# A change to a kernel

A Trainium2 kernel in raw Bass. Each change is traced through the code before it is run; then its result is given, and at the end why.

## The inputs

From the reference program:

~~~python
D_MODEL = 1024
BATCH = 1
SEQ = 512
DEPTH = 2
GRID_W = 64
CTX_LEN = 256
BRANCH_W = D_MODEL // 2
N_BRANCH = 3
M_HEADS = 4
M_DV = BRANCH_W // M_HEADS
M_DQK = M_DV // 2
M_CHUNK = 128
M_INIT = -1e30
POOL_GROUPS = 4
POOL_GC = BRANCH_W // POOL_GROUPS
POOL_WINDOWS = (2, 4, 8, 16)
NA_HEADS = 8
NA_DH = BRANCH_W // NA_HEADS
NA_KH = 8
NA_KW = 16
N_EXPERTS = 16
EXPERT_FF = D_MODEL
EC_FACTOR = 2
ROPE_BASE = 10000.0
RMS_EPS = 1e-6
N_MOD = 6
SPLIT_SIZES = (M_HEADS * M_DQK, M_HEADS * M_DQK, M_HEADS * M_DV, M_HEADS * M_DV, 4 * M_HEADS,
               POOL_GROUPS * POOL_GC, NA_HEADS * NA_DH, NA_HEADS * NA_DH, NA_HEADS * NA_DH,
               N_BRANCH * D_MODEL)
PROJ_W = sum(SPLIT_SIZES)
kernel_name = 'hybrid_mlstm_pool_natten_ecmoe_dit'
_drawn_inputs = setup_inputs
def setup_inputs(seed: int = 0) -> dict:
    key = jax.random.key(seed)
    ks = jax.random.split(key, 20)
    f32 = jnp.float32
    def nrm(k, shape, scale):
        return jax.random.normal(k, shape, f32) * scale
    D = D_MODEL
    lin = jnp.linspace(3.0, 6.0, M_HEADS, dtype=f32)
    gb_base = jnp.zeros((4, M_HEADS), f32).at[1].set(lin).at[3].set(lin)
    return {
        'x': nrm(ks[0], (BATCH, SEQ, D), 1.0),
        'c': nrm(ks[1], (BATCH, D), 1.0),
        'ctx': nrm(ks[2], (BATCH, CTX_LEN, D), 1.0),
        'c_ctx': nrm(ks[3], (D,), 1.0),
        'norm_gain': 1.0 + nrm(ks[4], (DEPTH, 4, D), 0.05),
        'ada_w': nrm(ks[5], (DEPTH, D, N_MOD * D), 0.5 * D ** -0.5),
        'ada_b': nrm(ks[6], (DEPTH, N_MOD * D), 0.02),
        'w_in': nrm(ks[7], (DEPTH, D, PROJ_W), D ** -0.5),
        'mlstm_gate_bias': gb_base[None] + nrm(ks[8], (DEPTH, 4, M_HEADS), 0.1),
        'pool_w': nrm(ks[9], (DEPTH, POOL_GROUPS, POOL_GC, POOL_GC), POOL_GC ** -0.5),
        'pool_scale': 1.0 + nrm(ks[10], (DEPTH, BRANCH_W), 0.1),
        'na_rpb': nrm(ks[11], (DEPTH, NA_HEADS, 2 * NA_KH - 1, 2 * NA_KW - 1), 0.1),
        'w_branch': nrm(ks[12], (DEPTH, N_BRANCH, BRANCH_W, D), BRANCH_W ** -0.5),
        'w_out': nrm(ks[13], (DEPTH, D, D), D ** -0.5),
        'router_w': nrm(ks[14], (DEPTH, D, N_EXPERTS), D ** -0.5),
        'w_gate': nrm(ks[15], (DEPTH, N_EXPERTS, D, EXPERT_FF), D ** -0.5),
        'w_up': nrm(ks[16], (DEPTH, N_EXPERTS, D, EXPERT_FF), D ** -0.5),
        'w_down': nrm(ks[17], (DEPTH, N_EXPERTS, EXPERT_FF, D), EXPERT_FF ** -0.5),
    }
def setup_inputs(seed=0):
    import zlib
    import numpy as np
    out = dict(_drawn_inputs(seed))
    spreads = {}
    factors = {'na_rpb': 3.789}
    for name, (base, spread) in spreads.items():
        noise = np.random.default_rng([zlib.crc32(name.encode()), seed]).standard_normal(out[name].shape)
        drawn = base * np.exp(spread * noise) if base else spread * noise
        out[name] = __import__('jax').numpy.asarray(drawn.astype(out[name].dtype))
    for name, factor in factors.items():
        out[name] = (out[name] * factor).astype(out[name].dtype)
    return out
~~~

## The kernel

This version passes the check below. Parts that the changes do not touch are left out, as marked.

~~~python
import concourse.bass as bass
from concourse import mybir
from contextlib import ExitStack
F32 = mybir.dt.float32
F32R = mybir.dt.float32r
U32 = mybir.dt.uint32
ALU = mybir.AluOpType
ACT = mybir.ActivationFunctionType
AX = mybir.AxisListType
D, S, CTX, DEPTH = 1024, 512, 256, 2
TOK = S + CTX
P = 128
# ... lines 13 to 30 left out
CI, CU, CL, CMF, CMB, CNM, CED, CCOS, CSIN, CSEL = 0, 128, 256, 384, 512, 640, 768, 832, 1088, 1344
# ... lines 32 to 64 left out
def build(nc, A, out):
    ctx = ExitStack()
    with ctx:
# ... lines 68 to 70 left out
        def sem(name):
            if name not in made:
                made[name] = ctx.enter_context(nc.semaphore(name))
            return made[name]
# ... lines 75 to 84 left out
        zone = sb("zone", ZW)
# ... lines 86 to 100 left out
        def cut(area, off, pattern=None, width=None, parts=P, **k):
            ap = area[0:parts, off:off + width]
            return ap.rearrange(pattern, **k) if pattern else ap
# ... lines 104 to 119 left out
        ident = cst[:, CI:CI + P]
# ... lines 121 to 209 left out
        yjunk = cut(zone, 8192, None, 1024)
        xst = [cut(zone, at_, None, 1024) for at_ in (11264, 14336)]
        xT = [cut(zone, at_, "p (k t) -> p k t", 1024, k=KD) for at_ in (7168, 21504)]
        lg4 = [cut(zone, 22528 + P * i, None, P) for i in range(2)]
        xn = cut(zone, 12288, "p (t d) -> p t d", 6144, t=NT)
        junk = cut(zone, 24600, None, 1024)
        affT = cut(zone, 24740, None, S, parts=128)
        tv = cut(zone, 25500, None, 16, parts=128)
        ti = cut(zone, 25600, None, 16, parts=128).bitcast(U32)
        top_v = cut(zone, 25520, None, 64, parts=2 * NE)
        tif = cut(zone, 25680, None, 96, parts=2 * NE)
        idx_f = cut(zone, 25780, None, NE)
        gidx = cut(zone, 25800, None, NE + 2).bitcast(U32)
        icur = cut(zone, 25820, None, 1).bitcast(U32)
        twide = cut(zone, 26100, "p (x g n) -> p x g n", 512, parts=2 * NE, x=2, g=2)
        gval = cut(zone, 25822, "p (g e) -> p g e", 2 * NE, g=2)
        sidx = cut(zone, 25854, "p (g e) -> p g e", 2 * NE, g=2).bitcast(U32)
        gcur = cut(zone, 25886, None, 2)
        iprev = cut(zone, 25888, None, 2).bitcast(U32)
        aexp = cut(zone, 25900, "p (t e) -> p t e", NT * NE, t=NT)
        asum, arec = cut(zone, 26000, None, NT), cut(zone, 26010, None, NT)
        xe = cut(zone, 18432, None, 1024)
        gained_last = [cut(zone, 4096 * i, None, 1024) for i in range(2)]
        gained = [cut(zone, 19456 + 1024 * i, None, 1024) for i in range(2)]
        xeT = cut(zone, 19456, "p (k c) -> p k c", 768, k=KD)
# ... lines 235 to 241 stand in the diff
        idxf, idx1 = cut(zone, 26620, None, NE), cut(zone, 26640, None, 1)
        HOT_BANKS = ((4, 5), (7, 6))
        LAST_PS = (2, 3, 0, 1)
        HELD = ((3, ((zone, 29744, 3), (x_raw, 4096, 1))), (5, ((x_raw, 5120, 1), (zone, 16384, 2), (zone, 27928, 1))))
        PS = [ctx.enter_context(nc.psum_tensor(f"ps{i}", [P, 1024], F32)) for i in range(4)]
        def bank(j):
            return PS[j // 2][:, (j % 2) * 512:(j % 2) * 512 + 512]
        v_dram = [dram(f"v_dram{l}", (S, BW)) for l in range(DEPTH)]
        xn_dram = [dram(f"xn_dram{l}", (TOK, D)) for l in range(DEPTH)]
        x_dram = [dram(f"x_dram{l}", (S, D)) for l in range(DEPTH)]
        moe_dram = [dram("moe_lat", (S, D)), dram("moe_ctx", (CTX, D))]
        mod_dram = dram("mod_dram", (2, D, 2))
        g_dram = [dram(f"g_dram{l}", (D, 2)) for l in range(DEPTH)]
        u_dram = [dram(f"u_dram{l}", (64, P)) for l in range(DEPTH)]
        units, filled = {}, [0] * 6
        def add(key, src, slot, pat, **k):
            filled[slot] += 1
            units[key] = (src, slot, filled[slot], pat, k)
        w_in, ada, wbr, wout = A["w_in"], A["ada_w"], A["w_branch"], A["w_out"]
        def kn512(w, c):
            return w[:, c:c + 512].rearrange("(k p) n -> p k n", p=P)
        def ada_rows2(l, j):
            g, u = j // 4, j % 4
            return ada[l][256 * u:256 * u + 256, 2048 * g:2048 * g + 2048].rearrange("(k p) n -> p k n", p=P)
        ORDER = ((("ada", 0), 0), (("ada", 1), 1), (("ada", 2), 2), (("ada", 3), 3), (("qk", 0), 1), (("qk", 1), 2), (("v", 0), 0),
# ... lines 267 to 292 left out
        SPLITS = [(name, half) for name in ("qk", "v", "o", "kn", "qn", "vn", "pu") for half in HALVES.get(name, (0, 1))] \
            + [(name, q) for q in range(12) for name in ("bg", "wb")]
        NSP = len(SPLITS)
        PER = dict(half=7, h_hi=8, x_back=80, hss=1, hroot=1, m_nd=12, m_qcs=12, logit=6, wa_hi=7, wa_lo=7, x_new=6, x_T=6, xT_a=6, xT_d=6, xst=6, rstx=6, route=6, lg4=6, n3_ss=6, x_tile=6, xn_out=48, pu=4, pw_in=16, rope=4,
                   qk_tr=6, qkT=6, m_s=12, m_qc=12, m_sd=12, m_num=12,
                   m_um=12, m_D=12, m_kv=10, m_vw=10, m_C=10, m_hs=6, mg_mm=24, mg_sg=24, mg_free=24,
                   mg_added=15, unit_done=96, br_hi=16, br_lo=12, gsil=16, hid=17, hid_T=16, hidL=16, icur=17, iprev=16, ig_free=17, xe_T=17, xeT=17, y_T=16,
                   yfm=32, ytm=17, xe_in=288, y_added=512, proj=12, proj_out=12, np=14, np_out=14, oproj=6,
                   osig=6, hfin=6, mT=6, mtr=6, tab_in=256, a_bm=16, a_s=48, a_exp=48, a_max=48, a_tr=48, a_rec=24,
                   a_pT0=24, a_pT1=24, a_pv=24, a_B=12, a_fin=12, pup=4, pin=4, pmap=4, y=6, yss=12)
        def w_ready(s):
            return sem(f"w_ready{s}")
        released = {}
        def n1_dve(l, what, n):
            return 18 * l + {"rstd": n + n // 2 + 1, "xn": n + n // 2 + 2, "scale": 10, "low": 11 + n}[what]
        WA_ORDER = (0, 1, None, 2, 3, 4, 5)
        def wa(l, t):
            return PER["wa_lo"] * l + WA_ORDER.index(t) + 1
        def nt(l):
            return NT if l == 0 else LT
        def TW(l):
            return P * nt(l)
        def streams(l):
            return [(0, 0, S)] + ([(1, S, CTX)] if l == 0 else [])
        def br_hi(b):
            return br_up[:, b] if b < 2 else br_lo[:, 0]
# ... lines 319 to 325 stand in the diff
        GATE_PE = ("gsel", "gsum", "gT", "gbc", "uT")
        GATE_DVE = ("fabs", "lf", "ga", "cm", "gexp", "uS")
        END_PE = ("h_used", "crow_mm", "afftr", "grow0", "grow1", "toptr")
        END_DVE = ("scale2", "acc7", "asub", "aff", "affT", "top", "icur0")
        END_ACT = ("aexp", "growS1")
        def end_pe(l, name):
            return len(END_PE) * l + END_PE.index(name) + 1
        def end_dve(l, name):
            return len(END_DVE) * l + END_DVE.index(name) + 1
        def end_act(l, name):
            return len(END_ACT) * l + END_ACT.index(name) + 1
        def gate_pe(l, name):
            return len(GATE_PE) * l + GATE_PE.index(name) + 1
        def gate_dve(l, name):
            return len(GATE_DVE) * l + GATE_DVE.index(name) + 1
        QK_BANKS, V_BANKS = (0, 1, 2, 3, 4, 5), (6, 0, 1, 2, 3, 4)
        def first_visit(r, c):
            return (FW.index(c) < BWD.index(c)) == (r == 0)
        def scan_outputs(l):
            return [(r, (FW, BWD)[r][st]) for st in range(6) for r in range(2) if (FW, BWD)[r][st] < nt(l)]
        def att_steps(l):
            st = [("L", hg, b, 2 * hg + i) for hg in range(2) for b in range(NB) for i in range(2)]
            if l == 0:
                st += [("C", hg, b, 2 * hg + i) for hg in range(2) for b in range(CT) for i in range(2)]
            return st
# ... lines 351 to 354 left out
        def _(pe):
            mm, tr = nc.tensor.matmul, nc.tensor.transpose
# ... lines 357 to 366 left out
            def rows3(dst, k, kk, t, w, start, stop, n0=0):
                for n, (a, b) in enumerate(((hi_r, w[0]), (hi_r, w[1]), (lo_r, w[0]))):
                    i = mm(dst[:, n0:512], a[:, k, t * P:(t + 1) * P], b[:, kk, n0:512], start=start and n == 0,
                           stop=stop and n == 2)
                return i
            def cols3(dst, k, kk, f, t0, tw, w, start, stop):
                for n, (a, b) in enumerate(((hi_r, w[0]), (hi_r, w[1]), (lo_r, w[0]))):
                    i = mm(dst[:, t0:t0 + tw], b[:, kk, f * P:(f + 1) * P], a[:, k, t0:t0 + tw],
                           start=start and n == 0, stop=stop and n == 2)
                return i
            def ada_unit(l, j, b):
                w = unit((l, "ada", l, j)).rearrange("p (k n) -> p k n", k=2)
                for kk in range(2):
                    k = 2 * (j % 4) + kk
                    for q in range(4):
                        i = mm(bank(b)[32 * q:32 * q + 32, :], csil[:, k, :], w[:, kk, 512 * q:512 * q + 512],
# ... lines 383 to 385 left out
            def ada_columns(l, g, b):
                pe.wait_ge(sem("ada_rows"), 3 * l + g + 1)
                for j in range(4):
                    i = tr(bank(b)[:, j * P:(j + 1) * P], modr[g][:, j, :], ident)
# ... lines 390 to 392 left out
            for l in range(DEPTH):
                first = l == 0
                if first:
                    pe.wait_ge(sem("stage_in"), 80 * DEPTH)
                    for j in range(DEPTH):
                        i = tr(bank(0)[:, j * P:j * P + NP_ROWS], stage[j][0:NP_ROWS, :], ident[0:NP_ROWS, 0:NP_ROWS])
                    i.then_inc(sem("stage_T"), 1)
                    pe.wait_ge(sem("csil"), 1)
                def early_columns(tiles=range(NT)):
                    for t in tiles:
# ... lines 403 to 406 left out
                        for k in range(3):
                            i = tr(PS[k][:, t * P:(t + 1) * P], xn[:, t, k * P:(k + 1) * P], ident)
# ... lines 409 to 419 left out
                for k in range(3, KD):
# ... lines 421 to 424 left out
                    for t in range(NT):
                        i = tr(PS[k % 4][:, t * P:(t + 1) * P], xn[:, t, k * P:(k + 1) * P], ident)
                    i.then_inc(sem("n1_T"), 1)
                def gate_weights():
                    pe.wait_ge(sem("gw_in"), 48 * (l + 1))
                    for n, (src, k) in enumerate([(src, k) for src in (hi_r, lo_r) for k in range(KD)]):
                        q = k % 4
                        for _, t0, tw in both():
                            i = mm(PS[3][32 * q:32 * q + 32, t0:t0 + tw], gw[:, k, :], src[:, k, t0:t0 + tw].bitcast(F32),
                                   start=(n < 4), stop=(n >= 12), skip_group_check=True)
                    i.then_inc(sem("narrow"), 1)
                b7 = bank(7)
                def select_gates():
                    pe.wait_ge(sem("part"), l + 1)
                    for r in range(2):
                        for st in range(6):
                            c = (FW, BWD)[r][st]
                            i = mm(b7[:, r * 48 + st * 8:r * 48 + st * 8 + 8], part[:, c * P:(c + 1) * P],
                                   cst[:, CSEL + 8 * r:CSEL + 8 * r + 8], start=True, stop=True)
                    i.then_inc(sem("gate_pe"), 1)
                def gate_sums():
                    pe.wait_ge(sem("gate_dve"), gate_dve(l, "lf"))
                    mm(b7[:, 96:120], tri_f, lf[:, 0, 0:24], start=True, stop=True)
                    mm(b7[:, 120:144], tri_b, lf[:, 1, 0:24], start=True, stop=True)
                    mm(b7[:, 144:192], ones[:, :], lf[:, :, 0:24], start=True, stop=True).then_inc(sem("gate_pe"), 1)
                def gate_rows():
                    pe.wait_ge(sem("gate_dve"), gate_dve(l, "ga"))
                    tr(b7[0:64, 192:320], ga.rearrange("p r c -> p (r c)"), ident).then_inc(sem("gate_pe"), 1)
                def maxima_back():
                    pe.wait_ge(sem("gate_dve"), gate_dve(l, "cm"))
                    mm(b7[:, 320:384], amx[0:64, 0:1].to_broadcast([64, P]), ident[0:64, 0:64], start=True, stop=True)
                    tr(b7[:, 384:448], cm, ident[0:64, 0:64]).then_inc(sem("gate_pe"), 1)
                def u_rows():
                    pe.wait_ge(sem("gate_dve"), gate_dve(l, "gexp"))
                    tr(b7[0:64, 192:320], ucol.rearrange("p r c -> p (r c)"), ident).then_inc(sem("gate_pe"), 1)
                def qk_turn(j):
# ... lines 461 to 469 left out
                    for x in range(0 if c < nt(l) else 2, 4):
                        i = tr(bank((5, 7)[j % 2])[:, x * P:(x + 1) * P], qk_tm[:, c, x * P:(x + 1) * P], ident)
# ... lines 472 to 508 left out
                def pair_scores(u):
# ... lines 510 to 512 left out
                    for h in range(MH):
                        q0 = 64 * (h % 2)
                        i = mm(bank(4 + h % 2)[:, (h // 2) * P:(h // 2 + 1) * P], kT[q0:q0 + 64, h // 2, c * P:(c + 1) * P],
                               qT[q0:q0 + 64, h // 2, c * P:(c + 1) * P], start=True, stop=True)
                    i.then_inc(sem("m_s"), 1)
                def state_terms(n):
# ... lines 519 to 525 left out
                    for h in range(MH):
                        q0 = 64 * (h % 2)
                        i = mm(bank(2 + h % 2)[:, (h // 2) * 129:(h // 2) * 129 + 129],
# ... lines 529 to 535 left out
                for n in range(12):
                    st, r = n // 2, n % 2
                    c = (FW, BWD)[r][st]
                    if st < 5:
# ... lines 540 to 542 left out
                        for h in range(MH):
                            q0 = 64 * (h % 2)
                            i = mm(bank(6)[q0:q0 + 64, (h // 2) * 129:(h // 2) * 129 + 129],
                                   qk_tm[:, c, 256 + h * 64:256 + h * 64 + 64], vws[n % 2][:, h, :], start=True, stop=True)
                        i.then_inc(sem("m_kv"), 1)
                    if n in steps_out:
# ... lines 549 to 555 left out
                        for h in range(MH):
                            i = mm(bank(h % 2)[:, (h // 2) * 129:(h // 2) * 129 + 129], sdT[u % 2][:, h * P:(h + 1) * P],
# ... lines 558 to 565 left out
                def head_cols(t):
# ... lines 567 to 569 left out
                    for j in range(KB):
                        i = tr(bank(4 + t % 2)[:, j * P:(j + 1) * P], hfin[t % 2][:, j * P:(j + 1) * P], ident)
# ... lines 572 to 625 left out
                def scores(n):
# ... lines 627 to 629 left out
                    for part in ((0, 1) if kind == "L" else (1,)):
                        for q in range(2):
                            q0 = 64 * q
                            sp_ = bank(2 * (n % 2) + q)
                            if part == 0:
                                mm(sp_[:, 0:256], qnL[q0:q0 + 64, f, b, :],
                                   knT[q0:q0 + 64, f, 0:S].rearrange("p (j c) -> p j c", c=GW)[:, :, KSTART[b]:KSTART[b] + KC],
                                   start=True, stop=True)
                            else:
                                qs = qnL[q0:q0 + 64, f, b, :] if kind == "L" else qnC[q0:q0 + 64, f, b * P:(b + 1) * P]
                                mm(sp_[:, 256:512], qs, knT[q0:q0 + 64, f, S:TOK], start=True, stop=True)\
                                    .then_inc(sem("a_s"), 1)
                def turn(n):
                    pe.wait_ge(sem("a_exp"), l * PER["a_exp"] + 2 * n + 2)
                    for q in range(2):
                        if n:
                            pe.wait_ge(sem(f"a_pT{q}"), l * PER[f"a_pT{q}"] + n)
                        for j in lo_cols(n):
                            i = tr(bank(4 + q)[:, j * P:(j + 1) * P], pr[n % 2][q][:, j * P:(j + 1) * P], ident)
                        i.then_inc(sem("a_tr"), 1)
                def values(n):
# ... lines 651 to 658 left out
                    b7 = bank(6 + grp % 2)
                    for j in lo_cols(n):
                        v = vw[grp % 2][:, j, :] if j < 2 else vctx[:, j - 2, :]
                        for q in range(2):
                            h = 2 * f + q
                            mm(b7[64 * q:64 * q + 64, (n % 2) * P:(n % 2 + 1) * P],
# ... lines 665 to 667 left out
                    for q in range(2):
                        x = 2 * (n % 2) + q
                        i = mm(b7[64 * q:64 * q + 64, (2 + n % 2) * P:(3 + n % 2) * P],
                               rrec[:, x:x + 1].to_broadcast([P, 64]), ident, start=True, stop=True)
# ... lines 672 to 723 left out
                for n, gi in enumerate(POOL_ORDER):
# ... lines 725 to 729 left out
                    for _, t0, tw in streams(l):
                        i = mm(PS[2 * (n % 2)][:, t0:t0 + tw], pw[:, gi, :], pin[:, gi, t0:t0 + tw], start=True, stop=True)
# ... lines 732 to 734 left out
                for n in range(3 * KD):
# ... lines 736 to 745 left out
                    for _, t0, tw in streams(l):
                        for k in range(KB):
                            for x, (b, w) in enumerate(((br_hi(bi), wb[0]), (br_hi(bi), wb[1]), (br_lo[:, bi], wb[0]))):
                                i = mm(pb[:, t0:t0 + tw], w[:, k, (f % 2) * P:(f % 2 + 1) * P], b[:, k, t0:t0 + tw],
                                       start=(k == 0 and x == 0), stop=(k == KB - 1 and x == 2))
                    i.then_inc(sem("mg_mm"), 1)
                def out_part(t, j, ks):
                    for k in ks:
                        whi, wlo = [x(j, k // 4).rearrange("p (k n) -> p k n", k=4)[:, k % 4, :] for x in (wo_hi, wo_lo)]
                        for x, (a, b) in enumerate(((hi_r, whi), (hi_r, wlo), (acc_r, whi))):
                            i = mm(PS[t % 2][:, j * 512:(j + 1) * 512], a[:, k, t * P:(t + 1) * P], b,
                                   start=(k == 0 and x == 0), stop=(k == KD - 1 and x == 2))
                    return i
                def x_cols(t):
# ... lines 760 to 763 left out
                    for k in range(KD):
                        i = tr(PS[2][:, k * P:(k + 1) * P], x_sb[:, t, k * P:(k + 1) * P], ident)
                    i.then_inc(sem("x_T"), 1)
                def route(t):
# ... lines 768 to 771 left out
                    for k in range(KD):
                        q = k % 4
                        i = mm(bank(6)[32 * q:32 * q + 32, 0:P], rwA[t // LT][:, k, :], xT[t % 2][:, k, :],
                               start=(k < 4), stop=(k >= 4), skip_group_check=True)
                    i.then_inc(sem("route"), 1)
                def sums(t):
                    pe.wait_ge(sem("lg4"), l * PER["lg4"] + t + 1)
                    mm(bank(7)[:, t * NE:(t + 1) * NE], lg4[t % 2], cst[:, CSEL:CSEL + NE], start=True, stop=True)                        .then_inc(sem("logit"), 1)
                def shift_rows(s):
                    pe.wait_ge(sem("end_dve"), end_dve(l, "scale2"))
                    for k in range(KD):
                        i = mm(bank(0)[:, s * NE:(s + 1) * NE], cS(l, 1)[:, k, s:s + 1].to_broadcast([P, P]), rw[:, k, :],
# ... lines 784 to 827 left out
                for t in range(LT):
                    i = tr(bank(7)[0:2 * NE, t * P:(t + 1) * P], affn[:, t, :], ident)
                i.then_inc(sem("end_pe"), 1)
                pe.wait_ge(sem("end_dve"), end_dve(l, "affT"))
                for s in range(2):
                    for k in range(KD):
                        i = mm(PS[2 + s][:, k * P:(k + 1) * P], cG[1][:, k, s:s + 1].to_broadcast([P, P]), ident,
# ... lines 835 to 838 left out
                pair = ident[0:2 * NE, 0:2 * NE]
                tr(bank(1)[0:ns, 0:2 * NE], tif[:, 0:ns], pair)
                for x in range(2):
                    for g in range(len(SETS[l])):
                        c = (1 + 2 * x + g) * 2 * NE
                        i = tr(bank(1)[:, c:c + 2 * NE], twide[:, x, g, :], pair)
                i.then_inc(sem("end_pe"), 1)
                def rows_of(k):
                    if near_rows(l):
                        return xe[0:ns, 512 * (k // 4) + k % 4:512 * (k // 4) + 512:4]
                    return xe[0:ns, k * P:(k + 1) * P]
                def gather_T(e, add_):
                    pe.wait_ge(sem("xe_in"), l * PER["xe_in"] + 16 * e + 16 * (1 + add_))
                    pe.sem_inc(sem("turn"), 1)
                    for k in range(KD):
                        i = tr(PS[0][:, k * 128:k * 128 + ns], rows_of(k), ident[0:ns, 0:ns])
                    i.then_inc(sem("xe_T"), 1)
                gather_T(0, 0)
                pe.wait_ge(sem("early_in"), 32 * (l + 1))
                pe.wait_ge(sem("end_act"), end_act(l, "growS1"))
                def in_half(s, gi):
                    w = slot_ap(s).rearrange("p (k n) -> p k n", k=4)
                    _, c0, M, G, _ = SETS[l][gi]
                    W = D // G
                    for k in range(4 * (s % 2), 4 * (s % 2) + 4):
                        for j in range(G):
                            i = mm(bank(((2, 4), (3, 5))[s // 2][gi])[j * M:(j + 1) * M, 0:W], xeT[:, k, c0:c0 + M],
                                   w[:, k % 4, j * W:(j + 1) * W], start=(k == 0), stop=(k == KD - 1))
                    return i
                def out_half(s, gi):
                    w = slot_ap(s).rearrange("p (k n) -> p k n", k=4)
                    _, _, M, G, _ = SETS[l][gi]
                    W = D // G
# ... lines 872 to 878 stand in the diff
                    pe.wait_ge(sem("oh_add"), 4 * e + (t + 1))
                    pe.sem_inc(sem("turn"), 1)
                    for j in range(2):
                        i = mm(bank(HOT_BANKS[t % 2][j]), oh[64 * j:64 * j + 64, t * P:(t + 1) * P],
                               ytm[64 * j:64 * j + 64, 0:512], start=True, stop=True)
                    i.then_inc(sem("oh_mm"), 1)
                with pe.Fori(0, NE) as e:
                    pe.wait_ge(sem("xeT"), l * PER["xeT"] + e + 1)
                    for s in (0, 2):
                        if s == 2:
                            pe.wait_ge(sem("ytm"), l * PER["ytm"] + e + 1)
                            pe.sem_inc(sem("turn"), 1)
                            if not first:
                                pe.wait_ge(sem("oh"), e + 1)
                                pe.sem_inc(sem("turn"), 1)
                        for half in range(2):
                            if not first and s == 2:
                                place(e, 2 * half)
                                place(e, 2 * half + 1)
                            pe.wait_ge(w_ready(s + half), e * 16 + 16 * (moe_base[l][s + half] + 1))
                            pe.sem_inc(sem("turn"), 1)
                            i = in_half(s + half, 0)
                            if not first:
                                i.then_inc(sem("unit_done"), 1)
                        if first:
                            i.then_inc(sem(("gate_L", "up_L")[s // 2]), 1)
                            for half in range(2):
                                in_half(s + half, 1).then_inc(sem("unit_done"), 1)
                    pe.wait_ge(sem("hid"), l * PER["hid"] + e + 2)
                    if not first:
                        pe.wait_ge(sem("oh_add"), 4 * e + 6)
                        pe.sem_inc(sem("turn"), 1)
                    for b in range(4):
                        i = tr(bank(6)[:, b * P:(b + 1) * P], hidm[:, b:512:4] if near_rows(l) else hidm[:, b * P:(b + 1) * P], ident)
                    i.then_inc(sem("hid_T"), 1)
                    gather_T(e, 1)
# ... lines 915 to 922 stand in the diff
                    for s in (4, 5):
                        pe.wait_ge(w_ready(s), e * 16 + 16 * (moe_base[l][s] + 1))
                        pe.sem_inc(sem("turn"), 1)
                        i = out_half(s, 0)
                        if not first:
                            i.then_inc(sem("unit_done"), 1)
                    if first:
                        pe.wait_ge(sem("hidC"), e + 1)
                        pe.sem_inc(sem("turn"), 1)
                        for s in (4, 5):
                            out_half(s, 1).then_inc(sem("unit_done"), 1)
                if not first:
                    pe.wait_ge(sem("oh_add"), 4 * NE + 2)
                    pe.wait_ge(sem("xeT"), l * PER["xeT"] + NE + 1)
                    for t in range(LT):
                        if t == 3:
                            pe.wait_ge(sem("ytm"), l * PER["ytm"] + NE + 1)
                        for j in range(2):
                            mm(PS[LAST_PS[t]][:, 512 * j:512 * j + 512], ident, xn[:, t, 512 * j:512 * j + 512], start=True, stop=False)
                        if t == 0:
                            pe.wait_ge(sem("ytm"), l * PER["ytm"] + NE + 1)
                            pe.wait_ge(sem("oh"), NE + 1)
                        for j in range(2):
                            i = mm(PS[LAST_PS[t]][:, 512 * j:512 * j + 512], oh[64 * j:64 * j + 64, t * P:(t + 1) * P],
                                   ytm[64 * j:64 * j + 64, 0:512], start=False, stop=True)
                        i.then_inc(sem("y_last"), 1)
        @block.scalar
        def _(act):
# ... lines 951 to 972 left out
            for l in range(DEPTH):
# ... lines 974 to 1190 left out
                for n, gi in enumerate(POOL_ORDER):
                    act.wait_ge(sem("pmap"), l * PER["pmap"] + n + 1)
                    A_(brT[:, 1, gi, 0:TW(l)], PS[2 * (n % 2)][:, 0:TW(l)], ACT.Copy, scale=pcol[l][:, 96 + gi:97 + gi])\
# ... lines 1194 to 1287 left out
                def act_expert(e):
# ... lines 1289 to 1299 left out
                    A_(hidL.rearrange("p b g m -> p (b g m)"), bank(6), ACT.Copy).then_inc(sem("hidL"), 1)
# ... lines 1301 to 1335 left out
        def _(dve):
# ... lines 1337 to 1386 left out
            for l in range(DEPTH):
# ... lines 1388 to 1433 left out
                b7 = bank(7)
                g4 = gates.rearrange("p (r c x) -> p r c x", r=2, c=NT)
                link(V.tensor_tensor(g4, b7[:, 0:96].rearrange("p (r c x) -> p r c x", r=2, c=NT),
# ... lines 1437 to 1448 left out
                gb = b7[:, 96:144].rearrange("p (r c) -> p r c", r=2)
# ... lines 1450 to 1453 left out
                link(V.tensor_copy(gTs, b7[0:64, 192:320]))
# ... lines 1455 to 1459 left out
                link(V.tensor_copy(amax.rearrange("p r c -> p (r c)"), b7[:, 320:384]))
                for r in range(2):
                    for h in range(MH):
                        V.tensor_tensor_scan(mprev[:, r, 4 + h:24:4], amax[:, r, h:20:4], b7[:, 144 + 24 * r + h:144 + 24 * r + 20:4],
# ... lines 1464 to 1467 left out
                V.tensor_tensor(a24[3], a24[0], b7[:, 384:448].rearrange("p (r c) -> p r c", r=2)[:, :, 0:24], ALU.max)
# ... lines 1469 to 1475 left out
                V.tensor_copy(uS, b7[0:64, 192:320]).then_inc(sem("gate_dve"), 1)
# ... lines 1477 to 1617 left out
                for n, gi in enumerate(POOL_ORDER):
                    w = WINDOWS[gi]
                    dve.wait_ge(sem("pu"), l * PER["pu"] + n + 1)
                    src, dst, step = pu, pA, 1
                    while step < w:
                        link(V.tensor_tensor(dst[:, gi, 0:PADW + 1 - 2 * step], src[:, gi, 0:PADW + 1 - 2 * step],
                                             src[:, gi, step:PADW + 1 - step], ALU.add))
                        src, dst, step = dst, (pB, pA)[dst is pB], 2 * step
                    for _, base, cnt in [(0, LCOL, S)] + ([(1, CCOL, CTX)] if first else []):
                        for side, p0 in enumerate((base, base + cnt - 8)):
                            e0 = CED + gi * 16 + side * 8
                            lo = p0 - w // 2
                            V.tensor_tensor(src[:, gi, lo:lo + 8], src[:, gi, lo:lo + 8], cst[:, e0:e0 + 8], ALU.mult)
                    dve.drain()
                    for _, base, t0, cnt in [(0, LCOL, 0, S)] + ([(1, CCOL, S, CTX)] if first else []):
                        lo = base - w // 2
                        i = V.scalar_tensor_tensor(pin[:, gi, t0:t0 + cnt], src[:, gi, lo:lo + cnt], 1.0 / w,
                                                   pu[:, gi, base:base + cnt], ALU.mult, ALU.subtract)
# ... lines 1636 to 1758 left out
                ns = nslot[l]
                for s, c0, M, _, _ in SETS[l]:
                    i = V.tensor_scalar(idx_f[c0:c0 + M, :], bank(1)[c0:c0 + M, NE * s:NE * s + NE], float(S * s), None, ALU.add)
                link(i)
                V.tensor_copy(gidx[0:ns, 0:NE], idx_f[0:ns, :])
                V.tensor_copy(gidx[0:ns, NE:NE + 2], bank(1)[0:ns, 0:2])
                for g in range(len(SETS[l])):
                    V.tensor_copy(gval[:, g, :], bank(1)[:, 32 + 48 * g:48 + 48 * g])
                    i = V.tensor_copy(sidx[:, g, :] if first else idxf, bank(1)[:, 96 + 48 * g:112 + 48 * g])
                link(i)
                V.tensor_copy(icur[0:ns, :], gidx[0:ns, 0:1]).then_inc(sem("end_dve"), 1)
                eA, eS = (mxA, mxS) if near_rows(l) else (cA[1], cS(l, 1))
                def modulate(tag_e):
                    ps = PS[0][:, :].rearrange("p (k c) -> p k c", k=KD)
                    for s, c0, cw in [(0, 0, 64)] + ([(1, 64, 32)] if first else []):
                        V.tensor_tensor(xeT[:, :, c0:c0 + cw], ps[:, :, c0:c0 + cw],
                                        eA[:, :, s:s + 1].to_broadcast([P, KD, cw]), ALU.mult)
                    dve.drain()
                    for s, c0, cw in [(0, 0, 64)] + ([(1, 64, 32)] if first else []):
                        i = V.tensor_tensor(xeT[:, :, c0:c0 + cw], xeT[:, :, c0:c0 + cw],
                                            eS[:, :, s:s + 1].to_broadcast([P, KD, cw]), ALU.add)
                    i.then_inc(sem("xeT"), 1)
                dve.drain().then_inc(sem("hid"), 1)
                if first:
                    dve.drain().then_inc(sem("hid_c"), 1)
# ... lines 1784 to 1790 stand in the diff
                    for j in range(2):
                        i = V.tensor_tensor(xn[:, t, 512 * j:512 * j + 512], xn[:, t, 512 * j:512 * j + 512],
                                            bank(HOT_BANKS[t % 2][j]), ALU.add)
                    i.then_inc(sem("oh_add"), 1)
                if not first:
                    for x in range(2):
                        dve.wait_ge(sem(f"xn_out{x}"), l * PER["xn_out"] + 8 * nt(l))
                    V.memset(xn[:, 0:LT, :], 0.0)
                    V.memset(ytm[:, 0:512], 0.0)
                    V.memset(oh, 0.0)
                    dve.drain().then_inc(sem("oh"), 1)
                    dve.drain().then_inc(sem("oh_add"), 2)
                    dve.wait_ge(sem("fills_in"), 16 * NT + 16)
                with dve.Fori(0, NE) as e:
                    ng = len(SETS[l])
                    if first:
                        dve.wait_ge(sem("ig_free"), e + 1)
                        V.tensor_copy(gcur[:, 0:ng], gval[:, 0:ng, bass.ds(e, 1)].rearrange("p g o -> p (g o)"))
                        V.tensor_copy(iprev[:, 0:ng], sidx[:, 0:ng, bass.ds(e, 1)].rearrange("p g o -> p (g o)"))\
                            .then_inc(sem("iprev"), 1)
                    else:
                        dve.wait_ge(sem("ytm"), l * PER["ytm"] + e + 1)
                        V.tensor_copy(gcur[:, 0:1], gval[:, 0, bass.ds(e, 1)]).then_inc(sem("iprev"), 1)
                        for t in range(LT):
                            placed(e, t)
                        V.tensor_copy(idx1, idxf[:, bass.ds(e, 1)])
                        dve.drain()
                        V.tensor_scalar(oh, iota, idx1, None, ALU.is_equal).then_inc(sem("oh"), 1)
                    if first:
                        dve.wait_ge(sem("up_L"), e + 1)
                    else:
                        dve.wait_ge(sem("unit_done"), l * PER["unit_done"] + 6 * e + 4)
                    dve.wait_ge(sem("gsil"), l * PER["gsil"] + e + 1)
                    V.tensor_tensor(hidm[:, 0:512], gsil[:, 0:512], bank(3), ALU.mult).then_inc(sem("hid"), 1)
                    if first:
                        dve.wait_ge(sem("unit_done"), 6 * e + 4)
                        dve.wait_ge(sem("gsil_c"), e + 1)
# ... lines 1828 to 1834 stand in the diff
                if not first:
                    dve.wait_ge(sem("end_act"), end_act(l, "growS1"))
                    for t in range(LT):
                        dve.wait_ge(sem("last_sq"), t + 1)
                        V.tensor_tensor(gained_last[t % 2], PS[LAST_PS[t]][:, :], grow[:, 0, :], ALU.mult)
                        dve.wait_ge(sem("n3_ss"), l * PER["n3_ss"] + t + 1)
                        link(V.reciprocal(rstd[:, t:t + 1], ss[:, t:t + 1]))
                        V.scalar_tensor_tensor(x_sb[:, t, :], gained_last[t % 2], rstd[:, t:t + 1], x_sb[:, t, :],
                                               ALU.mult, ALU.add).then_inc(sem("x_tile"), 1)
        @block.gpsimd
        def _(pool):
            G = nc.gpsimd
            def split(l, h, parts=1):
                slot = units[(l,) + SPLITS[h]][1]
                if h < 2:
                    pool.wait_ge(w_ready(slot), 16 * units[(l,) + SPLITS[h]][2])
                    G.tensor_copy(unit_hi(slot, ring_r), unit_lo(slot)).then_inc(sem("p_hi"), 1)
                    pool.wait_ge(sem("p_hi"), 2 * l + h + 1)
                else:
                    pool.wait_ge(sem("w_hi"), l * (NSP - 2) + h - 1)
                w = 2048 // parts
                for x in range(parts):
                    i = G.tensor_tensor(unit_lo(slot, ring_r)[:, x * w:x * w + w], unit_lo(slot)[:, x * w:x * w + w],
                                        unit_hi(slot, ring_r)[:, x * w:x * w + w].bitcast(F32), ALU.subtract)
                i.then_inc(sem("w_lo"), 1)
            pool.wait_ge(sem("const_in"), 16)
            for l in range(DEPTH):
# ... lines 1862 to 1917 left out
                                            .to_broadcast([P, ROWS, KC]), ALU.add)
                    i.then_inc(sem("a_bm"), 1)
                split(l, 13)
                split(l, 14)
                pool.wait_ge(sem("a_pv"), l * PER["a_pv"] + len(att_steps(l)))
                pool.dma_start(pw, A["pool_w"][l].rearrange("g p n -> p g n")).then_inc(sem("pw_in"), 16)
                def split_branch(q):
                    pool.wait_ge(sem("w_hi"), l * (NSP - 2) + SPLITS.index(("wb", q)) - 1)
                    G.tensor_tensor(branch_w(q, False, ring_r), branch_w(q, False), branch_w(q, True, ring_r).bitcast(F32), ALU.subtract)\
                        .then_inc(sem("w_lo"), 1)
                split_branch(0)
                for n in range(3 * KD):
                    bi, f, q = n // KD, n % KD, n // 2
                    if f % 2 == 0 and q < 11:
                        split(l, SPLITS.index(("bg", q + 1)))
                        split_branch(q + 1)
                    if bi and n < 3 * KD - 1:
                        pool.wait_ge(sem("mg_free"), l * PER["mg_free"] + n + 1)
                        G.tensor_tensor(acc[:, f, 0:TW(l)], acc[:, f, 0:TW(l)], sg[f % 2][:, 0:TW(l)], ALU.add)\
                            .then_inc(sem("mg_added"), 1)
                    if n in (19, 21):
                        h = n // 21
                        pool.wait_ge(sem("br_hi"), l * PER["br_hi"] + 13 + h)
                        G.tensor_tensor(wo_lo(0, h), wo_lo(0, h, False), wo_hi(0, h).bitcast(F32), ALU.subtract)\
                            .then_inc(sem("wo_lo0"), 1)
                if near_rows(l):
# ... lines 1944 to 1950 stand in the diff
                for t in range(nt(l)):
                    pool.wait_ge(sem("xst"), l * PER["xst"] + t + 1)
                    pool.dma_start(xn_dram[l][t * P:(t + 1) * P, :], xst[t % 2]).then_inc(sem(f"xn_out{t % 2}"), 16)
                ns = nslot[l]
                for x in range(2):
                    pool.wait_ge(sem(f"xn_out{x}"), l * PER["xn_out"] + 8 * nt(l))
                pool.wait_ge(sem("end_dve"), end_dve(l, "icur0"))
                if first:
                    pool.wait_ge(sem("fills_in"), 16 * NT)
                def gather():
                    G.indirect_dma_start(xe[0:ns, :], None, xn_dram[l][0:TW(l), :],
                                         bass.IndirectOffsetOnAxis(ap=icur[0:ns, 0:1], axis=0)).then_inc(sem("xe_in"), 16)
                gather()
                if first:
                    pool.drain().then_inc(sem("ig_free"), 1)
                pool.wait_ge(sem("icur"), l * PER["icur"] + 1)
                gather()
                with pool.Fori(0, NE) as e:
                    pool.wait_ge(sem("icur"), l * PER["icur"] + e + 2)
                    pool.sem_inc(sem("turn"), 1)
                    gather()
                    if first:
                        pool.wait_ge(sem("iprev"), e + 1)
                        pool.wait_ge(sem("ytm"), e + 2)
                        pool.sem_inc(sem("turn"), 1)
                        for g, (_, _, M, parts, c) in enumerate(SETS[l]):
# ... lines 1977 to 1986 left out
        def _(sp):
# ... lines 1988 to 1996 left out
            for l in range(DEPTH):
# ... lines 1998 to 2067 left out
                def rows_src(src):
                    return src.rearrange("o (p k) n -> p (o k) n", p=P) if near_rows(l) else src.rearrange("o (k p) n -> p (o k) n", p=P)
# ... lines 2070 to 2075 left out
                def expert_unit(e, s):
                    w, c = exp_src[s]
                    src = w[l][bass.ds(e, 1), c:c + 512, :]
                    if near_rows(l):
                        sp.dma_start(slot_ap(s), src.rearrange("o (p k) n -> p (o k n)", p=P)).then_inc(w_ready(s), 16)
                    else:
                        sp.dma_start(slot_ap(s).rearrange("p (k n) -> p k n", k=4),
                                     src.rearrange("o (k p) n -> p (o k) n", p=P)).then_inc(w_ready(s), 16)
                def hold(n):
                    at_ = 0
                    e, parts = HELD[n]
                    src = rows_src(A["w_down"][l][e:e + 1, 512:1024, :])
                    for area, o, rows in parts:
                        sp.dma_start(area[:, o:o + 1024 * rows].rearrange("p (k n) -> p k n", k=rows), src[:, at_:at_ + rows, :])\
                            .then_inc(sem("held_in"), 16)
                        at_ += rows
                if l > 0:
                    hold(0)
                for s in range(6):
                    if s < 3:
                        sp.wait_ge(sem(last[s][0]), last[s][1])
                    elif s == 4:
                        for x in range(2):
                            sp.wait_ge(sem(f"xn_out{x}"), l * PER["xn_out"] + 8 * nt(l))
                        sp.wait_ge(sem("logit"), l * PER["logit"] + nt(l))
                        if l > 0:
                            hold(1)
                        sp.wait_ge(sem("xe_in"), l * PER["xe_in"] + 16)
                    if s in (0, 2):
                        w = exp_src[s][0]
                        sp.dma_start(slot_ap(s)[:, 0:2048].rearrange("p (k n) -> p k n", k=2),
                                     rows_src(w[l][0:1, 0:512, :])[:, 0:2, :]).then_inc(w_ready(s), 16)
                    else:
                        expert_unit(0, s)
                if near_rows(l):
                    sp.dma_start(iota, A["iota"]).then_inc(sem("fills_in"), 16)
                def refill(e, n=6):
                    for s in range(n):
                        sp.wait_ge(sem("unit_done"), l * PER["unit_done"] + 6 * e + (s - 5))
                        sp.sem_inc(sem("turn"), 1)
                        expert_unit(e, s)
                if l == 0:
                    with sp.Fori(1, NE) as e:
                        refill(e)
                else:
                    at_e = 1
                    for held, _ in HELD:
                        with sp.Fori(at_e, held) as e:
                            refill(e)
                        refill(held, 5)
                        at_e = held + 1
                    with sp.Fori(at_e, NE) as e:
                        refill(e)
                for s in range(6):
                    last[s] = ("unit_done", l * PER["unit_done"] + 6 * NE - 5 + s)
                if l + 1 < DEPTH:
                    for j in range(3):
                        load((l + 1, "ada", l + 1, j))
                if l == 0:
                    for t in range(nt(l)):
                        if t % LT == 0:
                            sp.wait_ge(sem(("y_lat", "y_ctx")[t // LT]), 16 * NE)
                        sp.dma_start(xn[:, t, :], moe_dram[t // LT][t % LT * P:(t % LT + 1) * P, :]).then_inc(sem(f"moe_in{t}"), 16)
# ... lines 2139 to 2170 left out
~~~

## The check

Each version is built for the chip and then run in the instruction-level simulator with its race detector on. The run must end, and the outputs must be finite and agree with the reference within bounds. A version can fail by a data race, a semaphore race, a deadlock, NaN or inf, wrong values, a read of memory that it has not written, or a refusal by the build. The simulator fills memory that was never written with NaN and refuses most reads of bytes that still belong to an earlier tile.

## Change 1, to the kernel above

~~~diff
--- before.py
+++ after.py
@@ -235,7 +235,7 @@
         gsil = cut(zone, 20224, None, 768)
         hidm = cut(zone, 20992, None, 768)
         hidL = cut(zone, 21760, "p (b g m) -> p b g m", 512, b=4, g=2)
-        hidC = cut(zone, 22272, "p (b g m) -> p b g m", 256, b=2, g=4)
+        hidC = cut(zone, 22272, "p (b h m) -> p b h m", 256, b=4, h=2)
         ytm = cut(zone, 22528, None, 768)
         oh = cut(zone, 23296, None, S)
         iota = cut(zone, 28976, None, S)
@@ -319,7 +319,7 @@
         def both():
             return [(0, 0, S), (1, S, CTX)]
         def near_rows(l):
-            return l > 0
+            return l >= 0
         SETS = [[(0, 0, 64, 2, 0), (1, 64, 32, 4, 512)], [(0, 0, 64, 2, 0)]]
         nslot = [96, 64]
         FW, BWD = [4, 5, 0, 1, 2, 3], [5, 4, 3, 2, 1, 0]
@@ -872,7 +872,7 @@
                     for k in range(4 * (s % 2), 4 * (s % 2) + 4):
                         for j in range(G):
                             i = mm(bank((3, 5)[gi])[j * M:(j + 1) * M, 0:W],
-                                   hidL[:, k % 4, k // 4, :] if gi == 0 else hidC[:, k % 2, k // 2, :],
+                                   hidL[:, k % 4, k // 4, :] if gi == 0 else hidC[:, k % 4, k // 4, :],
                                    w[:, k % 4, j * W:(j + 1) * W], start=(k == 0), stop=(k == KD - 1))
                     return i
                 def place(e, t):
@@ -915,8 +915,10 @@
                     if first:
                         pe.wait_ge(sem("hid_c"), e + 2)
                         pe.sem_inc(sem("turn"), 1)
-                        for b in range(2):
-                            i = tr(bank(7)[:, b * P:(b + 1) * P], hidm[:, 512 + b * P:512 + (b + 1) * P], ident)
+                        for b in range(4):
+                            for g in range(2):
+                                i = mm(bank(7)[64 * g:64 * g + 64, b * P:(b + 1) * P], hidm[:, 512 + b:768:4], ident,
+                                       start=True, stop=True)
                         i.then_inc(sem("hid_Tc"), 1)
                     pe.wait_ge(sem("hidL"), l * PER["hidL"] + e + 1)
                     pe.sem_inc(sem("turn"), 1)
@@ -1784,7 +1786,7 @@
                 dve.wait_ge(sem("xe_T"), l * PER["xe_T"] + 1)
                 V.tensor_copy(icur[0:ns, :], gidx[0:ns, 1:2]).then_inc(sem("icur"), 1)
                 if near_rows(l):
-                    dve.wait_ge(sem("mod_out"), 64)
+                    dve.wait_ge(sem("mod_out"), 64 * l + 64)
                 modulate(0)
                 def placed(e, t):
                     dve.wait_ge(sem("oh_mm"), 4 * e + (t + 1))
@@ -1828,7 +1830,9 @@
                         V.tensor_tensor(hidm[:, 512:768], gsil[:, 512:768], bank(5)[:, 0:256], ALU.mult)\
                             .then_inc(sem("hid_c"), 1)
                         dve.wait_ge(sem("hid_Tc"), e + 1)
-                        V.tensor_copy(hidC.rearrange("p b g m -> p (b g m)"), bank(7)[:, 0:256]).then_inc(sem("hidC"), 1)
+                        b7 = bank(7).rearrange("p (b h g m) -> p b h g m", b=4, h=2, g=2)
+                        V.tensor_copy(hidC[0:64], b7[0:64, :, :, 0, :])
+                        V.tensor_copy(hidC[64:128], b7[64:128, :, :, 1, :]).then_inc(sem("hidC"), 1)
                     dve.wait_ge(sem("xe_T"), l * PER["xe_T"] + e + 2)
                     V.tensor_copy(icur[0:ns, :], gidx[0:ns, bass.ds(e + 2, 1)]).then_inc(sem("icur"), 1)
                     modulate(e)
@@ -1944,7 +1948,7 @@
                     pool.wait_ge(sem("end_dve"), end_dve(l, "scale2"))
                     for i, src in enumerate((cA[1], cS(l, 1))):
                         pool.dma_start(mod_dram[i].rearrange("(k p) s -> p k s", p=P), src).then_inc(sem("mod_out"), 16)
-                    pool.wait_ge(sem("mod_out"), 32)
+                    pool.wait_ge(sem("mod_out"), 64 * l + 32)
                     for i, dst in enumerate((mxA, mxS)):
                         pool.dma_start(dst.rearrange("p (h k) s -> p h (k s)", h=2),
                                        mod_dram[i].rearrange("(h p k) s -> p h (k s)", h=2, p=P)).then_inc(sem("mod_out"), 16)
~~~

### Trace

1. The diff, in order.
 - `hidC` keeps its 256 words at zone 22272 but is viewed as b=4, h=2, m=32.
 - `near_rows(l)` becomes true for layer 0. It steers `rows_of`, the bank 6 transposes, the pool's `mod_out` DMAs, the DVE `mod_out` wait, `eA, eS`, `rows_src`, `expert_unit` and SP's `iota` DMA on `fills_in`.
 - `out_half` indexes `hidC[:, k % 4, k // 4, :]`.
 - PE fills bank 7 with eight matmuls over all 512 columns, in place of two transposes over 256.
 - DVE waits for `mod_out` at `64 * l + 64`.
 - DVE copies `hidC` in two halves of 64 partitions, and rebinds `b7`.
 - Pool waits for `mod_out` at `64 * l + 32`.

2. Does the new `hidC` match the down-projection rows? In layer 0, gi=1 has M=32, G=4, W=256, so `hidm[32j+m, 512+w]` holds hidden unit 256j+w of slot m. With near rows, the half h of `w_down` puts row 512h+4p+kk at partition p, index kk. With p = 64g+c that row is 256(2h+g)+4c+kk, so j=2h+g and w=4c+kk.
 The matmul for b=kk takes `hidm[:, 512 + b:768:4]` as stationary, [128,64], and writes 64 partitions from 64g, free index 32j+m. The view `(b h g m)` of 512 = 4·2·2·32 gives j=2h+g. The copies take g=0 for partitions 0–63 and g=1 for 64–127. Trips: k=0 reads kk=0,h=0; k=5 reads kk=1,h=1; k=7 reads kk=3,h=1. All match.

3. Are the new operands legal? The output starts at partition 0 or 64, which the Trainium skill's tensor engine page allows as a column tile. It has 128 fp32 columns in one bank, and contraction is over 128 partitions on both sides. Each matmul starts and stops its own group with no later accumulation, so cleared `has_written` bits harm nothing. DVE reads PSUM and writes fp32 SBUF on equal partitions, with one PSUM input.

4. Is bank 7 safe with twice the column blocks? PE waits `hid_c` e+2. At e=0 that is the initial drain increment plus DVE's product. At e=1 the third increment follows trip 0's `hidC` copies in DVE's FIFO. DVE reads only after `hid_Tc` e+1, attached to the last matmul, and matmuls complete in program order. `hidC` is incremented by the second copy, behind the first in the same FIFO. The old `hidC` readers finish before rewriting: DVE waits `unit_done` 6e+4, and at e=1 that is 10, past the six of trip 0. The `b7` rebinding is undone by `b7 = bank(7)` at the next layer's start. Closed.

5. The gather and gate side: slot rows hold d = 512·half+4p+kk, and `rows_of(k)` reads `512 * (k // 4) + k % 4` with step 4. For k=6 both give 512+4p+2. ns=96 rows suit `ident[0:ns, 0:ns]`. `hidm[:, b:512:4]` in bank 6 is the same M=64 layout that layer 1 uses. The remaining part of expert 0's first units, signalled by `early_in`, is loaded in left-out lines, so its layout cannot be checked.

6. `mod_out`: two writes of `mod_dram` give 32, two reads give 64, and layer 1 gives 96 and 128. Pool waits 32 then 96; DVE waits 64 then 128. Are layer 1's writes after layer 0's reads? Pool waits for layer 1's `scale2`, a DVE event after DVE's layer 0 wait for 64. Closed. Row `512h+4p+k` of `mod_dram` lands at index 4h+k of `mxA`, as step 5 needs; both streams s are carried. The addresses of `mxA` and `mxS` are left out.

7. The untouched branch `if near_rows(l): sp.dma_start(iota, A["iota"]).then_inc(sem("fills_in"), 16)` now runs twice. With `NT` = 6 the fills give 96. Can layer 0's iota satisfy the pool's `pool.wait_ge(sem("fills_in"), 16 * NT)` in place of a fill? SP waits `xe_in` at 16 before slot 4 in layer 0, and that is the first gather, issued by the pool behind its own wait for 96. So the iota increment comes after that wait, and layer 0 is free of this mix-up.

8. What does the second iota do? `fills_in` reaches 112 from layer 0's iota and 128 from layer 1's. DVE in layer 1 still waits `dve.wait_ge(sem("fills_in"), 16 * NT + 16)`, which is 112. That is already reached by the copy from layer 0. DVE then executes `V.tensor_scalar(oh, iota, idx1, None, ALU.is_equal)` while layer 1's DMA may still be writing zone 28976–29487. Does another semaphore order them? `w_ready` belongs to other DMAs, and the Trainium skill's DMA page says that completion is not FIFO per issuing engine. No printed wait covers 128. The access is therefore unordered.

9. Are the two iota writes ordered with each other? No printed layer 0 wait covers 112, since `iota` is consumed only under `if not first`. Layer 1's DMA writes the same 512 words with no wait on the first one's completion. Any other tenant of those zone words in layer 1's early phases would meet the same unfinished write, though such tenants lie in left-out lines. The equal bytes do not order the accesses.

10. Is it also a semaphore race? The two outstanding iota increments can each supply the step to 112 on DVE's wait, so it can be named so. The overlapping unordered writes, and the read of `iota` against the second write, are memory conflicts in themselves. The first of them arises as soon as layer 1 touches those words.

11. Weighing: the transposed `hidC` layout, bank 7 and the `mod_out` counts hold. The fault is the doubled iota load with a threshold of 112 left unchanged. It is present on every schedule, since no printed edge orders the second load. The forecast is a data race on the `iota` words, with a semaphore race on `fills_in` as the nearest alternative.

Verdict before the run: it fails with a data race (chance of passing: 10 in 100).

### Result

The version failed with a data race.

~~~text
RaceCondition: Single-core race (core 0)
READ(zone) without proper synchronization with prior op WRITE(zone) that updates fills_in to 128, but this READ only waited on fills_in >= 112. The prior op is SDMA packets on HWDGE queue of SP (qSPDynamicHW) engines 0,1,2,3,4,5,6,7,8,9,10,11,12,13,14,15 (#407 on engine 0).
Prior Instruction I-13385 :  SP DMACopy out=[dt.float32@zone_set+28976:[[32816, 128], [1, 512]]] in=[dt.float32@in_iota_set:[[512, 128], [1, 512]]] queue=qSPDynamicHW mode=Copy oob_is_err=True cce_op=AluOpType.bypass single_packet=False ant_dge_precooked=True  update:S[fills_in]+=16
Current Instruction I-12285 : DVE TensorScalarPtr out=[dt.float32@zone_set+23296:[[32816, 128], [1, 512]]] in=[dt.float32@zone_set+28976:[[32816, 128], [1, 512]], dt.float32@zone_set+26640:[[32816, 128], [1, 1]]] op0=AluOpType.is_equal reverse0=False op1=AluOpType.bypass reverse1=False apply_transpose=False is_tensor_scalar_addr=False is_scalar_tensor_tensor=False is_tensor_tensor_scan=False negate_second_output=False  update:S[oh]++1
~~~

## Trying a fix

Step 8 found it: DVE's `is_equal` read of zone 28976 waits for `fills_in` >= 112, while SP's second `iota` DMA raises it to 128. The repair must leave one load, layer 1's, as the increment to 112; this also removes step 9's unordered double write.

~~~diff
--- before.py
+++ after.py
@@ -2112,5 +2112,5 @@
                     else:
                         expert_unit(0, s)
-                if near_rows(l):
+                if l > 0:
                     sp.dma_start(iota, A["iota"]).then_inc(sem("fills_in"), 16)
                 def refill(e, n=6):
~~~

Six fills give 96 and layer 1's single `iota` load gives 112, exactly what DVE waits for, so the read follows the write. The near-row layout stays in both layers. No new count or space is needed. The remaining risk is a fault the race hid: wrong values if the left-out load behind `early_in` keeps another row order in layer 0, or a clash at the left-out places of `mxA` and `mxS`. Passing is more likely. Chance of passing: 87 in 100.

The patched version passed the check.

The pass confirms that one `iota` load suffices, and the feared layout fault and clash at left-out places did not show in the simulator; the patched version was not run on a chip. The patch cures the fault and gives up only the redundant load. "The repair must leave one load" is too strong: with both loads kept, DVE could wait for 128. The try also speaks of an "unordered double write", but the two loads were already ordered with each other, as the hindsight shows.

## Why change 1 failed

The rule comes from the message: a read must wait for the count that its prior write produces, unless another wait or an explicit drain orders it after that write. The Trainium skill's DMA page agrees that only the full increment means the data has landed. Before the change, `near_rows(l)` was true in layer 1 alone, so the wait for `16 * NT + 16` covered exactly the load that DVE reads.

Both loads carry the same bytes. A chip therefore reads wrong values only if something overwrote those words between the two loads, and the places of any other buffers on those words are in left-out lines. Harm on a chip is unsettled and not run.

The trace in hindsight. The cause was reached rightly, and step 8 decided it.

Step 9 is wrong that nothing orders the two iota writes, and step 10 repeats it in "The first of them arises as soon as layer 1 touches those words". In layer 0 SP issues the refills after the iota load, both over 128 partitions and so over all 16 engines. PE waits for a refill's full `w_ready` count and then increments `unit_done`, for which SP waits before its later refills. The Trainium skill's DMA page says that a completion increment lands only after every earlier write from its engine, so the first iota write has landed long before SP issues the second. The run reported the later DVE read against the second write, and no write against write.

Step 10's semaphore race on `fills_in` is wrong too. The increment to 128 is ordered after the increments that DVE's wait for 112 counts, so it cannot stand in for one of them. No semaphore race was reported.

Steps 5, 6 and 9 rested partly on left-out lines: expert 0's `early_in` layout, the addresses of `mxA` and `mxS`, and other tenants of the iota words. The patched version keeps the new `hidC` layout, bank 7 matmuls and `mod_out` counts, so in the simulator the doubts of steps 5 and 6 close; it has no layer 0 iota load, so it does not test step 9's.

To carry over. When a condition that used to select one layer is widened to all, list every statement under it that increments a semaphore, and recompute the total against each absolute wait on that semaphore, including waits in lines that the diff does not show.
